# A change to a kernel

A Trainium2 kernel in Tile for eight cores. Each change is traced through the code before it is run; then its result is given, and at the end why.

## The inputs

From the reference program:

~~~python
D_MODEL = 1024
BATCH = 1
SEQ = 1024
DEPTH = 1
N_ATTN_HEADS = 8
HEAD_DIM = 64
ATTN_WIDTH = N_ATTN_HEADS * HEAD_DIM
N_CONV_GROUPS = 8
CONV_GROUP_DIM = 64
CONV_WIDTH = N_CONV_GROUPS * CONV_GROUP_DIM
CONV_KSIZE = 3
D_FF = 2816
Q_BLOCK = 128
N_SUBLAYERS = 3
N_MOD = 3
EPS = 1e-6
FFN_RES_WEIGHT = 0.5
MIX_IN_WIDTH = 3 * CONV_WIDTH + 3 * ATTN_WIDTH + 2 * D_MODEL
kernel_name = "hybrid_shortconv_stickbreaking_macaron_block"
_drawn_inputs = setup_float32
def setup_float32(seed: int = 0) -> dict:
    key = jax.random.key(0)
    ks = jax.random.split(key, 24)
    f32 = jnp.float32
    L, D = DEPTH, D_MODEL
    def nrm(k, shape, s):
        return jax.random.normal(k, shape, f32) * s
    return {
        "x": nrm(ks[0], (BATCH, SEQ, D), 1.0),
        "c": nrm(ks[1], (BATCH, D), 1.0),
        "w_ada": nrm(ks[2], (L, D, N_SUBLAYERS * N_MOD * D), 0.5 * D ** -0.5),
        "b_ada": nrm(ks[3], (L, N_SUBLAYERS * N_MOD * D), 0.02),
        "norm1_g": 1.0 + nrm(ks[4], (L, D), 0.02),
        "ffn1_w_gu": nrm(ks[5], (L, D, 2 * D_FF), D ** -0.5),
        "ffn1_w_down": nrm(ks[6], (L, D_FF, D), D_FF ** -0.5),
        "norm2_g": 1.0 + nrm(ks[7], (L, D), 0.02),
        "w_mix_in": nrm(ks[8], (L, D, MIX_IN_WIDTH), D ** -0.5),
        "b_merge": nrm(ks[9], (L, 2, D), 0.02),
        "conv_w": nrm(ks[10], (L, CONV_KSIZE, CONV_WIDTH), CONV_KSIZE ** -0.5),
        "w_conv_out": nrm(ks[11], (L, CONV_WIDTH, D), CONV_WIDTH ** -0.5),
        "w_attn_out": nrm(ks[12], (L, ATTN_WIDTH, D), ATTN_WIDTH ** -0.5),
        "w_out": nrm(ks[13], (L, D, D), D ** -0.5),
        "norm3_g": 1.0 + nrm(ks[14], (L, D), 0.02),
        "ffn2_w_gu": nrm(ks[15], (L, D, 2 * D_FF), D ** -0.5),
        "ffn2_w_down": nrm(ks[16], (L, D_FF, D), D_FF ** -0.5),
        "final_g": 1.0 + nrm(ks[17], (D,), 0.02),
    }
def setup_float32(seed=0):
    import zlib
    import numpy as np
    out = dict(_drawn_inputs(seed))
    spreads = {}
    factors = {'norm1_g': 8.0,
     'norm2_g': 7.217,
     'b_merge': 8.0,
     'norm3_g': 64.0,
     'final_g': 8.093,
     'w_attn_out': 3.04}
    for name, (base, spread) in spreads.items():
        noise = np.random.default_rng([zlib.crc32(name.encode()), seed]).standard_normal(out[name].shape)
        drawn = base * np.exp(spread * noise) if base else spread * noise
        out[name] = __import__('jax').numpy.asarray(drawn.astype(out[name].dtype))
    for name, factor in factors.items():
        out[name] = (out[name] * factor).astype(out[name].dtype)
    return out
def setup_inputs():
    return {k: jnp.asarray(v).astype(jnp.bfloat16) for k, v in setup_float32(0).items()}
~~~

## The kernel

This version passes the check below. Parts that the changes do not touch are left out, as marked.

~~~python
import concourse.bass as bass
import concourse.tile as tile
from concourse import mybir
BF = mybir.dt.bfloat16
F32 = mybir.dt.float32
ALU = mybir.AluOpType
AF = mybir.ActivationFunctionType
AX = mybir.AxisListType
GROUPS = [list(range(8))]
ALL = ("core_a", "core_b", "hbm")
P = 128
H = 64
EPS = 1e-6
HS = 2816 // 8
HT = ((0, 128), (128, 128), (256, 96))
# ... lines 16 to 24 left out
def kernel(tc, ins, outs):
# ... lines 26 to 29 left out
    def load(out, in_, depth=0, eng=None):
        i = (eng or nc.sync).dma_start(out=out, in_=in_)
        if depth:
# ... lines 33 to 36 left out
            paced.append(i)
        return i
    with (
        tc.sbuf_pool(name="wp", bufs=1) as wp,
        tc.sbuf_pool(name="ap", bufs=1) as ap,
        tc.sbuf_pool(name="sp", bufs=3) as sp,
        tc.psum_pool(name="pb", bufs=4) as pb,
        tc.psum_pool(name="pa", bufs=2) as pa,
    ):
        def b1(name, shape=None, dt=F32):
            return pb.tile(shape or [P, 512], dt, name=name, tag="b1")
        def b2(name):
            return pa.tile([P, 1024], F32, name=name, tag="b2")
# ... lines 50 to 53 left out
        wada = wp.tile([P, 9216], BF, name="wada", tag="Wg")
        load(wada[:, 0:2048], ins["w_ada"][0, :, 0:2048])
        vec = ap.tile([P, P], BF, name="vec")
        load(vec[0:72, :], ins["b_ada"][0, :].rearrange("(j p) -> j p", p=P))
        for i, nm in enumerate(("norm1_g", "norm2_g", "norm3_g")):
            load(vec[72 + 8 * i:80 + 8 * i, :], ins[nm][0, :].rearrange("(j p) -> j p", p=P))
        load(vec[96:112, :], ins["b_merge"][0, :, :].rearrange("t (j p) -> (t j) p", p=P), eng=nc.gpsimd)
        load(vec[112:124, :], ins["conv_w"][0, :, :].rearrange("t (j p) -> (t j) p", p=P), eng=nc.gpsimd)
        fgr = ap.tile([8, P], BF, name="fgr")
        load(fgr[:], ins["final_g"][:].rearrange("(j p) -> j p", p=P), eng=nc.gpsimd)
        def load_gu(nm, tag, depth=0):
            w = wp.tile([P, 8, 2, HS], BF, name=nm + "_s", tag=tag)
# ... lines 66 to 69 left out
        def load_dn(nm, tag, depth=0):
            w = wp.tile([P, 3, 1024], BF, name=nm + "_s", tag=tag)
# ... lines 72 to 76 left out
        D = 3
        wgu1 = load_gu("ffn1_w_gu", "wgu1")
# ... lines 79 to 81 left out
        ident = ap.tile([P, P], BF, name="ident")
        nc.gpsimd.memset(ident[:], 0.0)
        nc.gpsimd.affine_select(out=ident[:], in_=ident[:], pattern=[[-1, P]], compare_op=ALU.not_equal,
# ... lines 85 to 87 left out
        epst = ap.tile([P, 1], F32, name="epst")
        nc.vector.memset(epst[:], EPS)
        ones = ap.tile([P, P], BF, name="ones")
        nc.vector.memset(ones[:], 1.0)
        neg1 = ap.tile([P, P], BF, name="neg1")
        nc.vector.memset(neg1[:], -1.0)
        zer = ap.tile([P, P], BF, name="zer")
        nc.vector.memset(zer[:], 0.0)
        cact = ap.tile([P, 1], F32, name="cact")
        nc.scalar.activation(cact[:], craw[:], AF.Silu)
        chl = ap.tile([P, 2], BF, name="chl")
        nc.vector.tensor_copy(chl[:, 0:1], cact[:])
        nc.vector.tensor_tensor(chl[:, 1:2], cact[:], chl[:, 0:1], ALU.subtract)
        psv = b1("psv", [P, P], BF)
        nc.tensor.transpose(psv[:, 0:124], vec[0:124, :], ident[0:124, 0:124])
        vecT = ap.tile([P, 124], F32, name="vecT")
        nc.vector.tensor_copy(vecT[:], psv[:, 0:124])
        mod = ap.tile([P, 72], F32, name="mod")
        def ada(lo, hi, tag):
            n = hi - lo
            ps = b1("psada" + tag)
            for j in range(lo, hi):
                nc.tensor.matmul(ps[:, 2 * (j - lo):2 * (j - lo) + 2], lhsT=wada[:, j * P:(j + 1) * P], rhs=chl[:],
                                 start=True, stop=True)
            mine = ap.tile([P, n], F32, name="mine" + tag)
            nc.vector.tensor_reduce(mine[:], ps[:, 0:2 * n].rearrange("p (n t) -> p n t", t=2), AX.X, ALU.add)
            every = ap.tile([P, 8, n], F32, name="every" + tag)
            with tc.collective(replica_groups=GROUPS, shared_outs=[every[:]], sems=1, stream="ada" + tag) as cc:
                (recv,) = cc.sems
                inc = cc.remote_dma_broadcast_einops(every[:], mine[:], remote_sem=recv, repeat="R p f -> S p R f")
                cc.wait_inc(recv, inc, acquire=[every[:]])
            red = ap.tile([P, n], F32, name="red" + tag)
            nc.vector.tensor_reduce(red[:], every[:].rearrange("p r f -> p f r"), AX.X, ALU.add)
            nc.vector.tensor_tensor(mod[:, lo:hi], red[:], vecT[:, lo:hi], ALU.add)
        def gscale(i):
            gs = ap.tile([P, 8], F32, name="gs%d" % i)
            nc.vector.scalar_tensor_tensor(gs[:], in0=mod[:, 24 * i + 8:24 * i + 16], scalar=1.0,
                                           in1=vecT[:, 72 + 8 * i:80 + 8 * i], op0=ALU.add, op1=ALU.mult)
            return gs
        def gate_half(i):
            gh = ap.tile([P, 8], F32, name="gh%d" % i)
            nc.vector.tensor_scalar(gh[:], mod[:, 24 * i + 16:24 * i + 24], 0.5, None, ALU.mult)
            return gh
        ada(0, 16, "a")
        gs1 = gscale(0)
        junk = sp.tile([P, 1024], BF, name="junk", tag="w2", bufs=2)
        ssq = ap.tile([P, 1], F32, name="ssq")
        nc.scalar.activation(junk[:], xr[:], AF.Square, accum_out=ssq[:])
        ms = ap.tile([P, 1], F32, name="ms")
        nc.vector.tensor_scalar(ms[:], ssq[:], 1.0 / 1024, EPS, ALU.mult, ALU.add)
        inv1 = ap.tile([P, 1], F32, name="inv1")
        nc.gpsimd.tensor_tensor(inv1[:], ms[:], nhalf[:], ALU.pow)
        xn = ap.tile([P, 1024], BF, name="xn", tag="t1")
        nc.vector.tensor_scalar(xn[:], xr[:], inv1[:, 0:1], None, ALU.mult)
        xnT = ap.tile([P, 8, P], BF, name="xnT", tag="t2")
        pst = b1("pst", [P, 1024], BF)
        for d in range(8):
            nc.tensor.transpose(pst[:, d * P:(d + 1) * P], xn[:, d * P:(d + 1) * P], ident[:])
        xnf = xnT[:].rearrange("p a b -> p (a b)")
        nc.vector.tensor_copy(xnf[:, 0:512], pst[:, 0:512])
        nc.scalar.copy(xnf[:, 512:1024], pst[:, 512:1024])
        xT = ap.tile([P, 8, P], BF, name="xT")
        pst2 = b1("pst2", [P, 1024], BF)
        for d in range(8):
            nc.tensor.transpose(pst2[:, d * P:(d + 1) * P], xr[:, d * P:(d + 1) * P], ident[:])
        nc.scalar.copy(xT[:].rearrange("p a b -> p (a b)"), pst2[:])
        def gather(src, dst, n, chunks, name):
            m = 8 // chunks
            with tc.collective(replica_groups=GROUPS, shared_outs=[dst[:, n, :, :, :]], sems=chunks, stream=name) as cc:
                incs = []
                for i in range(chunks):
                    s = slice(i * m, (i + 1) * m)
                    incs.append(cc.remote_dma_broadcast_einops(
                        dst[:, n, s, :, :], src[:, s, n * H:(n + 1) * H], remote_sem=cc.sems[i],
                        repeat="R p k f -> S p k R f"))
                for i in range(chunks):
                    cc.wait_inc(cc.sems[i], incs[i], acquire=[dst[:, n, i * m:(i + 1) * m, :, :]])
        xna = ap.tile([P, 2, 8, 8, H], BF, name="xna", tag="A2")
        for n in range(2):
            gather(xnT, xna, n, 4, "xg%d" % n)
        for n in range(2):
# ... lines 169 to 184 stand in the diff
                for d in range(8):
                    pd = b1("pd")
# ... lines 187 to 243 stand in the diff
            load(wcv[:, k, :], wmi[:, k, 0:1536], D)
        wqk = wp.tile([P, 8, 1024], BF, name="wqk", tag="Wqkv_a")
        for k in range(8):
            load(wqk[:, k, :], wmi[:, k, 1536:2560], D)
        wv = wp.tile([P, 8, 512], BF, name="wv", tag="Wqkv_b")
        for k in range(0, 8, 2):
            load(wv[:, k:k + 2, :], wmi[:, k:k + 2, 2560:3072], D)
        wgt = wp.tile([P, 8, 2048], BF, name="wgt", tag="Wg")
        for g in range(2):
            for k in range(8):
                load(wgt[:, k, g * 1024:(g + 1) * 1024], wmi[:, k, 3072 + g * 1024:4096 + g * 1024], D)
        woo = ap.tile([P, 2, 4, 1024], BF, name="woo", tag="A2")
        wco, wao = woo[:, 0, :, :], woo[:, 1, :, :]
        for w, nm in ((wco, "w_conv_out"), (wao, "w_attn_out")):
            src = ins[nm][0, :, :].rearrange("(k p) n -> p k n", p=P)
            for k in range(4):
                load(w[:, k, :], src[:, k, :], D)
        wout = [wp.tile([P, 4, 1024], BF, name="wout0", tag="wgu1"), wp.tile([P, 4, 1024], BF, name="wout1", tag="wd1")]
        src = ins["w_out"][0, :, :].rearrange("(k p) n -> p k n", p=P)
        for k in range(8):
            load(wout[k // 4][:, k % 4, :], src[:, k, :], D)
        wgu2 = load_gu("ffn2_w_gu", "Wqkv_a", D)
        wd2 = load_dn("ffn2_w_down", "Wqkv_b", D)
        tri = ap.tile([P, P], BF, name="tri")
        nc.gpsimd.affine_select(out=tri[:], in_=neg1[:], pattern=[[-1, P]], compare_op=ALU.is_gt,
                                fill=0.0, base=0, channel_multiplier=1)
        maskn = ap.tile([P, P], BF, name="maskn")
        nc.gpsimd.affine_select(out=maskn[:], in_=zer[:], pattern=[[1, P]], compare_op=ALU.is_gt,
                                fill=NEG, base=0, channel_multiplier=-1)
        psf = b1("psf", [P, 8], BF)
        nc.tensor.transpose(psf[:], fgr[:], ident[0:8, 0:8])
        fgT = ap.tile([P, 8], F32, name="fgT")
        nc.vector.tensor_copy(fgT[:], psf[:])
        hsel = ap.tile([P, 2], F32, name="hsel")
        nc.vector.memset(hsel[:], 0.0)
        nc.vector.memset(hsel[0:64, 0:1], 1.0)
# ... lines 280 to 318 stand in the diff
        for k in range(8):
            nc.tensor.matmul(pv[:], lhsT=u2[:, k, :], rhs=wv[:, k, :], start=k == 0, stop=k == 7)
        vs = ap.tile([P, 8, 64], BF, name="vs")
        nc.vector.tensor_copy(vs[:].rearrange("p a b -> p (a b)"), pv[:])
        qt = ap.tile([P, 8, P], BF, name="qt", tag="t0")
        kt = ap.tile([P, 8, P], BF, name="kt", tag="t1")
        vh = ap.tile([P, 8, 64], BF, name="vh")
        with tc.collective(replica_groups=GROUPS, shared_outs=[qt[:], kt[:], vh[:]], sems=3, stream="qkv") as cc:
            incs = []
            for i, (dst, src) in enumerate(((kt, qks[:, 1, :, :, :]), (qt, qks[:, 0, :, :, :]), (vh, vs[:]))):
                s = src.rearrange("p c t f -> p (c t) f") if i < 2 else src
# ... lines 330 to 344 stand in the diff
        vv = ap.tile([P, 8, 2, 64], BF, name="vv")
        for i in range(2):
            nc.vector.tensor_copy(vv[:, :, i, :], vh[:])
        def banks(lo):
            return [(a, b) for a, b in ((lo, 512), (max(lo, 512), 1024)) if a < b]
        def segs(lo):
            return [(lo, lo + P)] + banks(lo + P)
# ... lines 352 to 364 stand in the diff
            for a, b in segs(lo):
                diag = a == lo
                nc.tensor.matmul(ps[:, a:b], lhsT=kz[:, lo:lo + P], rhs=qf[:, a:b], start=True, stop=not diag)
                if diag:
                    nc.tensor.matmul(ps[:, a:b], lhsT=ident[:], rhs=maskn[:], start=False, stop=True)
            spf = sp.tile([P, 1024], F32, name="spf", tag="spf", bufs=2)
            nc.scalar.activation(spf[:, lo:1024], ps[:, lo:1024], AF.Softplus, scale=0.125)
            nc.vector.scalar_tensor_tensor(dt(j, lo, 1024), in0=ps[:, lo:1024], scalar=0.125, in1=spf[:, lo:1024],
                                           op0=ALU.mult, op1=ALU.subtract)
            nc.gpsimd.tensor_copy(spt(j, lo, 1024), spf[:, lo:1024])
            if j > 0:
# ... lines 376 to 381 stand in the diff
        for j in range(7, -1, -1):
            lo = j * P
            ps = b2("pe")
            for a, b in segs(lo):
                nc.tensor.matmul(ps[:, a:b], lhsT=ident[:], rhs=dt(j, a, b), start=True, stop=False)
# ... lines 387 to 393 stand in the diff
                nc.tensor.matmul(po[n][:, a - n * 512:b - n * 512], lhsT=vv[:, j, :, :].rearrange("p a b -> p (a b)"),
                                 rhs=at[:, a:b], start=False, stop=j == 0)
        os_ = ap.tile([P, 8, P], BF, name="os_", tag="t2")
        of = os_[:].rearrange("p a b -> p (a b)")
        nc.scalar.copy(of[:, 0:512], po[0][:])
        nc.vector.tensor_copy(of[:, 512:1024], po[1][:])
        og = ap.tile([P, 8, P], BF, name="og", tag="t0")
        with tc.collective(replica_groups=GROUPS, shared_outs=[og[:]], sems=1, stream="og") as cc:
            i0 = cc.remote_dma_broadcast_einops(og[:], os_[:], remote_sem=cc.sems[0], rearrange="R p S f -> S p R f")
            cc.wait_inc(cc.sems[0], i0, acquire=[og[:]])
        og2 = ap.tile([P, 4, P], BF, name="og2")
# ... lines 405 to 411 stand in the diff
            t0 = sp.tile([P, P], F32, name="cv", tag="ccs", bufs=2)
            nc.vector.tensor_scalar(t0[:], vc[:, a, 0:P], vecT[:, 112 + a:113 + a], None, ALU.mult)
            for i in range(1, 3):
# ... lines 415 to 473 stand in the diff
~~~

## The check

Each version is built for the chip and then run in the instruction-level simulator with its race detector on. The run must end, and the outputs must be finite and agree with the reference within bounds. A version can fail by a data race, a semaphore race, a deadlock, NaN or inf, wrong values, a read of memory that it has not written, or a refusal by the build. The simulator fills memory that was never written with NaN and refuses most reads of bytes that still belong to an earlier tile. Tile gives a tile its slot at its first write; tiles of one tag take their slots in the order in which the code first writes them, while other ready work may be reordered; a deadlock over slots is found when the kernel is built.

## Change 1, to the kernel above

~~~diff
--- before.py
+++ after.py
@@ -169,16 +169,23 @@
             for k in range(8):
                 v = xna[:, n, k, :, :].rearrange("p r f -> p (r f)")
                 nc.vector.tensor_scalar(v, v, gs1[:, k:k + 1], mod[:, k:k + 1], ALU.mult, ALU.add)
-        def gate_up(u, wgu, hT, n):
-            for t, (h0, hn) in enumerate(HT):
-                pg, pu = b1("pg"), b1("pu")
-                for g, ps in ((0, pg), (1, pu)):
-                    for k in range(8):
-                        nc.tensor.matmul(ps[0:hn, :], lhsT=wgu[:, k, g, h0:h0 + hn],
-                                         rhs=u[:, n, k, :, :].rearrange("p r f -> p (r f)"), start=k == 0, stop=k == 7)
-                sg = sp.tile([P, 512], F32, name="sg", tag="spf", bufs=2)
-                nc.scalar.activation(sg[0:hn, :], pg[0:hn, :], AF.Silu)
-                nc.vector.tensor_tensor(hT[0:hn, t, n, :], pu[0:hn, :], sg[0:hn, :], ALU.mult)
+        scr = ap.tile([P, 1], F32, name="scr")
+        def table(func, after):
+            nc.scalar.activation(scr[0:after.shape[0], :], after, func, scale=0.0, bias=epst[0:after.shape[0], :])
+        def rows(n):
+            return slice(n * H, (n + 1) * H)
+        def cols(v, m, f):
+            return v.unsqueeze(2).broadcast_to([P, m, f])
+        def gate_up(u, wgu, hT, n, t):
+            h0, hn = HT[t]
+            pg, pu = b1("pg"), b1("pu")
+            for g, ps in ((0, pg), (1, pu)):
+                for k in range(8):
+                    nc.tensor.matmul(ps[0:hn, :], lhsT=wgu[:, k, g, h0:h0 + hn],
+                                     rhs=u[:, n, k, :, :].rearrange("p r f -> p (r f)"), start=k == 0, stop=k == 7)
+            sg = sp.tile([P, 512], F32, name="sg", tag="spf", bufs=2)
+            nc.scalar.activation(sg[0:hn, :], pg[0:hn, :], AF.Silu)
+            nc.vector.tensor_tensor(hT[0:hn, t, n, :], pu[0:hn, :], sg[0:hn, :], ALU.mult)
         def down(hT, wd, recv, n, name):
             with tc.collective(replica_groups=GROUPS, shared_outs=[recv[:, n, :, :, :]], sems=8, stream=name) as cc:
                 incs = []
@@ -187,57 +194,64 @@
                     for t, (h0, hn) in enumerate(HT):
                         nc.tensor.matmul(pd[:], lhsT=wd[0:hn, t, d * P:(d + 1) * P], rhs=hT[0:hn, t, n, :],
                                          start=t == 0, stop=t == 2)
-                    part = sp.tile([P, 8, H], BF, name="part", tag="part", bufs=4)
+                    part = sp.tile([P, 8, H], BF, name="part", tag="part", bufs=8)
                     pf = part[:].rearrange("p a b -> p (a b)")
                     nc.scalar.copy(pf, pd[:])
                     incs.append(cc.remote_dma_broadcast_einops(
                         recv[:, n, d, :, :], part[:], remote_sem=cc.sems[d], rearrange="R p S f -> S p R f"))
                 for d in range(8):
                     cc.wait_inc(cc.sems[d], incs[d], acquire=[recv[:, n, d, :, :]])
-        def rows(n):
-            return slice(n * H, (n + 1) * H)
-        def residual_norm(n, y, h, hprev, gh, inv):
+        def residual(n, recv, h, hprev, gh):
+            sq = sp.tile([P, 8, H], BF, name="sq", tag="sq", bufs=2)
+            for d in range(8):
+                ysum = sp.tile([P, H], F32, name="ysum", tag="ysum", bufs=2)
+                nc.vector.tensor_reduce(ysum[:], recv[:, n, d, :, :].rearrange("p r f -> p f r"), AX.X, ALU.add)
+                nc.vector.scalar_tensor_tensor(h[:, d, rows(n)], in0=ysum[:], scalar=gh[:, d:d + 1],
+                                               in1=hprev[:, d, rows(n)], op0=ALU.mult, op1=ALU.add)
+                if d % 2:
+                    nc.scalar.activation(sq[:, d - 1:d + 1, :], h[:, d - 1:d + 1, rows(n)], AF.Square)
+            return sq
+        def scaled(h, gs, rs):
+            f = rs.stop - rs.start
+            t = sp.tile([P, 8, f], F32, name="hn", tag="w2", bufs=2)
+            nc.vector.tensor_tensor(t[:], h[:, :, rs], cols(gs[:], 8, f), ALU.mult)
+            return t
+        def inverse_rms(sq, inv, rs, after=None):
+            f = rs.stop - rs.start
             pss = b1("pss")
             for d in range(8):
-                nc.vector.scalar_tensor_tensor(h[:, d, rows(n)], in0=y(d), scalar=gh[:, d:d + 1],
-                                               in1=hprev[:, d, rows(n)], op0=ALU.mult, op1=ALU.add)
-                sq = sp.tile([P, H], BF, name="sq", tag="sq")
-                nc.scalar.activation(sq[:], h[:, d, rows(n)], AF.Square)
-                nc.tensor.matmul(pss[:, 0:H], lhsT=ones[:], rhs=sq[:], start=d == 0, stop=d == 7)
-            rt = sp.tile([P, H], F32, name="rt", tag="rt", bufs=1)
-            nc.scalar.activation(rt[:], pss[:, 0:H], AF.Sqrt, scale=1.0 / 1024, bias=epst[:])
-            nc.vector.reciprocal(inv[:, rows(n)], rt[:])
-        def summed(recv, n):
-            def y(d):
-                ysum = sp.tile([P, H], F32, name="ysum", tag="ysum", bufs=2)
-                nc.vector.tensor_reduce(ysum[:], recv[:, n, d, :, :].rearrange("p r f -> p f r"), AX.X, ALU.add)
-                return ysum[:]
-            return y
-        def modulated(n, h, inv, gs, i, u):
-            t = sp.tile([P, 8, H], F32, name="hn", tag="w2", bufs=2)
-            nc.vector.tensor_tensor(t[:], h[:, :, rows(n)], inv[:, rows(n)].unsqueeze(1).broadcast_to([P, 8, H]), ALU.mult)
-            for d in range(8):
-                sc, sh = gs[:, d:d + 1], mod[:, 24 * i + d:24 * i + d + 1]
-                if d % 8 < 5:
-                    nc.vector.tensor_scalar(u[:, d, rows(n)], t[:, d, :], sc, sh, ALU.mult, ALU.add)
-                else:
-                    nc.scalar.activation(u[:, d, rows(n)], t[:, d, :], AF.Identity, scale=sc, bias=sh)
+                nc.tensor.matmul(pss[:, 0:f], lhsT=ones[:], rhs=sq[:, d, :], start=d == 0, stop=d == 7)
+            rt = sp.tile([P, H], F32, name="rt", tag="rt", bufs=2)
+            nc.scalar.activation(rt[:, 0:f], pss[:, 0:f], AF.Sqrt, scale=1.0 / 1024, bias=epst[:])
+            if after is not None:
+                table(after, rt[:, 0:1])
+            nc.vector.reciprocal(inv[:, rs], rt[:, 0:f])
+        def modulated(n, t, inv, i, u, m=4):
+            for c in range(0, 8, m):
+                w = sp.tile([P, m, H], F32, name="mw", tag="ccs", bufs=2)
+                nc.vector.tensor_tensor(w[:], t[:, c:c + m, :], inv[:, rows(n)].unsqueeze(1).broadcast_to([P, m, H]), ALU.mult)
+                nc.vector.tensor_tensor(u[:, c:c + m, rows(n)], w[:], cols(mod[:, 24 * i + c:24 * i + c + m], m, H), ALU.add)
         h1 = ap.tile([P, 8, P], F32, name="h1", tag="hA")
         u2 = ap.tile([P, 8, P], BF, name="u2", tag="umod")
         inv2 = ap.tile([P, P], F32, name="inv2")
         hT1 = ap.tile([P, 3, 2, 512], BF, name="hT1", tag="hT")
         recv1 = ap.tile([P, 2, 8, 8, H], BF, name="recv1", tag="A4")
-        gate_up(xna, wgu1, hT1, 0)
+        for t in range(3):
+            gate_up(xna, wgu1, hT1, 0, t)
         ada(16, 72, "b")
         gh1, gh2, gh3 = gate_half(0), gate_half(1), gate_half(2)
         gs2, gs3 = gscale(1), gscale(2)
         down(hT1, wd1, recv1, 0, "d10")
-        gate_up(xna, wgu1, hT1, 1)
-        residual_norm(0, summed(recv1, 0), h1, xT, gh1, inv2)
-        modulated(0, h1, inv2, gs2, 1, u2)
+        sq = residual(0, recv1, h1, xT, gh1)
+        gate_up(xna, wgu1, hT1, 1, 0)
+        hs = scaled(h1, gs2, rows(0))
+        inverse_rms(sq, inv2, rows(0), AF.Silu)
+        modulated(0, hs, inv2, 1, u2)
+        gate_up(xna, wgu1, hT1, 1, 1)
+        gate_up(xna, wgu1, hT1, 1, 2)
+        table(AF.Sqrt, hT1[0:96, 2, 1, 0:1])
         down(hT1, wd1, recv1, 1, "d11")
-        residual_norm(1, summed(recv1, 1), h1, xT, gh1, inv2)
-        modulated(1, h1, inv2, gs2, 1, u2)
+        sq = residual(1, recv1, h1, xT, gh1)
         wmi = ins["w_mix_in"][0, :, :].rearrange("(k p) n -> p k n", p=P)
         wcv = wp.tile([P, 8, 1536], BF, name="wcv", tag="Wconv")
         for k in range(8):
@@ -280,39 +294,42 @@
         nc.vector.memset(hsel[64:128, 1:2], 1.0)
         hmask = ap.tile([P, 1], F32, name="hmask")
         nc.vector.tensor_copy(hmask[:], hsel[:, bass.ds(pidv % 2, 1)])
-        hb = ap.tile([P, 16], F32, name="hb")
-        nc.vector.tensor_scalar(hb[:], vecT[:, 96:112], 0.5, None, ALU.mult)
-        def mixin(w, c0, cnt, n, name):
-            ps = b1(name, [P, cnt, H])
+        def mixin(ps, w, c0, cnt, n, first=True):
             for c in range(cnt):
                 for k in range(8):
                     nc.tensor.matmul(ps[:, c, :], lhsT=w[:, k, c0 + c * P:c0 + (c + 1) * P],
-                                     rhs=u2[:, k, rows(n)], start=k == 0, stop=k == 7)
+                                     rhs=u2[:, k, rows(n)], start=first and k == 0, stop=k == 7)
             return ps
         vc = ap.tile([P, 4, P + 2], F32, name="vc")
         cbs = ap.tile([P, 4, P], F32, name="cbs")
         def conv_in(n):
-            pcc = mixin(wcv, 512, 8, n, "pcc")
+            pcc = mixin(b1("pcc", [P, 8, H]), wcv, 512, 8, n)
             ccs = sp.tile([P, 4, H], F32, name="ccs", tag="ccs", bufs=2)
             nc.scalar.copy(ccs[:], pcc[:, 0:4, :])
             nc.vector.tensor_tensor(vc[:, :, 2 + n * H:2 + (n + 1) * H], pcc[:, 4:8, :], ccs[:], ALU.mult)
-            pcb = mixin(wcv, 0, 4, n, "pcb")
+            pcb = mixin(b1("pcb", [P, 4, H]), wcv, 0, 4, n)
             nc.scalar.copy(cbs[:, :, rows(n)], pcb[:])
-        th = [ap.tile([P, 8, P], F32, name="tg%d" % g) for g in range(2)]
+        th = ap.tile([P, 16, P], F32, name="th")
         def gates(n):
+            pgt = b2("pgt").rearrange("p (c f) -> p c f", f=H)
             for g in range(2):
-                pgt = mixin(wgt, g * 1024, 8, n, "pgt")
-                for c in range(8):
-                    nc.scalar.activation(th[g][:, c, rows(n)], pgt[:, c, :], AF.Tanh, scale=0.5,
-                                         bias=hb[:, g * 8 + c:g * 8 + c + 1])
+                nc.tensor.matmul(pgt[:, g * 8:(g + 1) * 8, :], lhsT=vec[0:124, :],
+                                 rhs=cols2(ident[0:124, 96 + 8 * g:104 + 8 * g]), start=True, stop=False)
+                mixin(pgt[:, g * 8:(g + 1) * 8, :], wgt, g * 1024, 8, n, first=False)
+            return nc.scalar.activation(th[:, :, rows(n)], pgt, AF.Tanh, scale=0.5)
+        def cols2(v):
+            return v.unsqueeze(2).broadcast_to([124, 8, H])
         qks = ap.tile([P, 2, 4, 2, P], BF, name="qks", tag="hB")
         def qk_in(n):
-            pqk = mixin(wqk, 0, 8, n, "pqk")
+            pqk = mixin(b1("pqk", [P, 8, H]), wqk, 0, 8, n)
             v = pqk[:].rearrange("p (g c) f -> p g c f", g=2)
             nc.scalar.copy(qks[:, :, :, 0, rows(n)], v)
             nc.vector.tensor_copy(qks[:, :, :, 1, rows(n)], v)
         conv_in(0)
         qk_in(0)
+        hs = scaled(h1, gs2, rows(1))
+        inverse_rms(sq, inv2, rows(1), AF.Tanh)
+        modulated(1, hs, inv2, 1, u2, 8)
         gates(0)
         qk_in(1)
         pv = b1("pv")
@@ -330,15 +347,8 @@
                 incs.append(cc.remote_dma_broadcast_einops(dst[:], s, remote_sem=cc.sems[i], rearrange="R p S f -> S p R f"))
             for i, dst in enumerate((kt, qt, vh)):
                 cc.wait_inc(cc.sems[i], incs[i], acquire=[dst[:]])
-        conv_in(1)
-        hal = ap.tile([P, 4, 2], F32, name="hal")
-        nc.vector.tensor_copy(hal[:], vc[:, :, P:P + 2])
-        halo = ap.tile([P, 9, 8], F32, name="halo")
-        nc.vector.memset(halo[:, 0, :], 0.0)
-        with tc.collective(replica_groups=GROUPS, shared_outs=[halo[:, 1:9, :]], sems=1, stream="halo") as cc:
-            i0 = cc.remote_dma_broadcast_einops(halo[:, 1:9, :], hal[:].rearrange("p a b -> p (a b)"),
-                                                remote_sem=cc.sems[0], repeat="R p f -> S p R f")
-            cc.wait_inc(cc.sems[0], i0, acquire=[halo[:, 1:9, :]])
+        gates(1)
+        table(AF.Softplus, th[:, 0, H:H + 1])
         qf = qt[:].rearrange("p r f -> p (r f)")
         kz = ap.tile([P, 1024], BF, name="kz", tag="t2")
         nc.vector.tensor_scalar(kz[:], kt[:].rearrange("p r f -> p (r f)"), hmask[:, 0:1], None, ALU.mult)
@@ -352,13 +362,13 @@
         tris = ap.tile([P, 8192], BF, name="tris", tag="A4")
         spo = [sum(1024 - i * P for i in range(j)) - j * P for j in range(8)]
         sao = [4608 + sum(896 - i * P for i in range(j)) - (j + 1) * P for j in range(7)]
-        dts = ap.tile([P, 4608], BF, name="dts", tag="hT")
+        att = wp.tile([P, 4608 + 4 * 1024], BF, name="att", tag="Wg")
         def spt(j, a, b):
             return tris[:, spo[j] + a:spo[j] + b]
         def sall(j, a, b):
             return tris[:, sao[j] + a:sao[j] + b]
         def dt(j, a, b):
-            return dts[:, spo[j] + a:spo[j] + b]
+            return att[:, spo[j] + a:spo[j] + b]
         for j in range(7, -1, -1):
             lo = j * P
             ps = b2("pz")
@@ -376,6 +386,16 @@
                 nc.vector.tensor_copy(sall(j - 1, lo, lo + P), spt(j, lo, lo + P))
                 if j < 7:
                     nc.vector.tensor_tensor(sall(j - 1, lo + P, 1024), sall(j, lo + P, 1024), spt(j, lo + P, 1024), ALU.add)
+        table(AF.Exp, spf[:, 0:1])
+        conv_in(1)
+        hal = ap.tile([P, 4, 2], F32, name="hal")
+        nc.vector.tensor_copy(hal[:], vc[:, :, P:P + 2])
+        halo = ap.tile([P, 9, 8], F32, name="halo")
+        nc.vector.memset(halo[:, 0, :], 0.0)
+        with tc.collective(replica_groups=GROUPS, shared_outs=[halo[:, 1:9, :]], sems=1, stream="halo") as cc:
+            i0 = cc.remote_dma_broadcast_einops(halo[:, 1:9, :], hal[:].rearrange("p a b -> p (a b)"),
+                                                remote_sem=cc.sems[0], repeat="R p f -> S p R f")
+            cc.wait_inc(cc.sems[0], i0, acquire=[halo[:, 1:9, :]])
         po = [b1("po0"), b1("po1")]
         for n in range(2):
             nc.tensor.matmul(po[n][:], lhsT=zer[:], rhs=qf[:, n * 512:(n + 1) * 512], start=True, stop=False)
@@ -387,7 +407,7 @@
                 if a > lo:
                     nc.tensor.matmul(ps[:, a:b], lhsT=neg1[:], rhs=sall(j, a, b), start=False, stop=False)
                 nc.tensor.matmul(ps[:, a:b], lhsT=tri[:], rhs=spt(j, a, b), start=False, stop=True)
-            at = sp.tile([P, 1024], BF, name="at", tag="part", bufs=4)
+            at = att[:, 4608 + (j % 4) * 1024:5632 + (j % 4) * 1024]
             nc.scalar.activation(at[:, lo:1024], ps[:, lo:1024], AF.Exp)
             for a, b in banks(lo):
                 n = a // 512
@@ -405,7 +425,6 @@
         ogv = og[:].rearrange("p (a t) f -> p a t f", t=2)
         nc.vector.tensor_copy(og2[0:64, :, :], ogv[0:64, :, 0, :])
         nc.vector.tensor_copy(og2[64:128, :, :], ogv[64:128, :, 1, :])
-        gates(1)
         nc.vector.tensor_copy(vc[:, :, 0:2], halo[:, bass.ds(pidv, 1), :].rearrange("p o (a b) -> p (o a) b", a=4))
         yc = ap.tile([P, 4, P], BF, name="yc")
         for a in range(4):
@@ -415,59 +434,126 @@
                 nc.vector.scalar_tensor_tensor(t0[:], in0=vc[:, a, i:P + i], scalar=vecT[:, 112 + 4 * i + a:113 + 4 * i + a],
                                                in1=t0[:], op0=ALU.mult, op1=ALU.add)
             nc.vector.tensor_tensor(yc[:, a, :], cbs[:, a, :], t0[:], ALU.mult)
-        def outproj(w, y, n, name):
-            ps = b1(name, [P, 8, H])
-            for d in range(8):
+        def outproj(w, y, n, d0, name):
+            ps = b1(name, [P, 4, H])
+            for d in range(4):
                 for k in range(4):
-                    nc.tensor.matmul(ps[:, d, :], lhsT=w[:, k, d * P:(d + 1) * P], rhs=y[:, k, rows(n)],
+                    nc.tensor.matmul(ps[:, d, :], lhsT=w[:, k, (d0 + d) * P:(d0 + d + 1) * P], rhs=y[:, k, rows(n)],
                                      start=k == 0, stop=k == 3)
             return ps
-        def gated(t, ps, n):
-            nc.vector.scalar_tensor_tensor(t[:, :, rows(n)], in0=t[:, :, rows(n)], scalar=1.0, in1=ps[:],
-                                           op0=ALU.add, op1=ALU.mult)
+        def gated(g, d0, ps, n):
+            t = th[:, 8 * g + d0:8 * g + d0 + 4, rows(n)]
+            nc.vector.scalar_tensor_tensor(t, in0=t, scalar=1.0, in1=ps[:], op0=ALU.add, op1=ALU.mult)
         for n in range(2):
-            gated(th[0], outproj(wco, yc, n, "pya"), n)
+            for d0 in (0, 4):
+                gated(0, d0, outproj(wco, yc, n, d0, "pya"), n)
         h2 = ap.tile([P, 8, P], F32, name="h2", tag="hB")
         inv3 = ap.tile([P, P], F32, name="inv3")
         u3 = ap.tile([P, 8, P], BF, name="u3", tag="t0")
         u3a = wp.tile([P, 2, 8, 8, H], BF, name="u3a", tag="Wconv")
         mg = ap.tile([P, 8, P], BF, name="mg", tag="t1")
+        def merged(n, d0):
+            gated(1, d0, outproj(wao, og2, n, d0, "pyb"), n)
+            nc.vector.tensor_tensor(mg[:, d0:d0 + 4, rows(n)], th[:, d0:d0 + 4, rows(n)], th[:, 8 + d0:12 + d0, rows(n)], ALU.add)
+        def mixed(n, d0, sq):
+            pw = b1("pw", [P, 4, H])
+            for d in range(d0, d0 + 4):
+                for k in range(8):
+                    nc.tensor.matmul(pw[:, d - d0, :], lhsT=wout[k // 4][:, k % 4, d * P:(d + 1) * P],
+                                     rhs=mg[:, k, rows(n)], start=k == 0, stop=k == 7)
+            w = sp.tile([P, 4, H], F32, name="rw", tag="ccs", bufs=2)
+            nc.vector.tensor_tensor(w[:], pw[:], cols(gh2[:, d0:d0 + 4], 4, H), ALU.mult)
+            nc.vector.tensor_tensor(h2[:, d0:d0 + 4, rows(n)], w[:], h1[:, d0:d0 + 4, rows(n)], ALU.add)
+            nc.scalar.activation(sq[:, d0:d0 + 4, :], h2[:, d0:d0 + 4, rows(n)], AF.Square)
         for n in range(2):
-            gated(th[1], outproj(wao, og2, n, "pyb"), n)
-            nc.vector.tensor_tensor(mg[:, :, rows(n)], th[0][:, :, rows(n)], th[1][:, :, rows(n)], ALU.add)
-            pw = b1("pw", [P, 8, H])
-            for d in range(8):
-                for k in range(8):
-                    nc.tensor.matmul(pw[:, d, :], lhsT=wout[k // 4][:, k % 4, d * P:(d + 1) * P],
-                                     rhs=mg[:, k, rows(n)], start=k == 0, stop=k == 7)
-            residual_norm(n, lambda d: pw[:, d, :], h2, h1, gh2, inv3)
-            modulated(n, h2, inv3, gs3, 2, u3)
-            gather(u3, u3a, n, 4, "ug%d" % n)
+            for d0 in (0, 4):
+                merged(n, d0)
+        table(AF.Sqrt, mg[:, 0, 0:1])
+        sqs = [sp.tile([P, 8, H], BF, name="sq", tag="sq", bufs=2) for n in range(2)]
+        mixed(0, 0, sqs[0])
+        mixed(0, 4, sqs[0])
+        hs = scaled(h2, gs3, rows(0))
+        mixed(1, 0, sqs[1])
+        inverse_rms(sqs[0], inv3, rows(0))
+        modulated(0, hs, inv3, 2, u3)
+        gather(u3, u3a, 0, 4, "ug0")
+        mixed(1, 4, sqs[1])
+        hs = scaled(h2, gs3, rows(1))
+        inverse_rms(sqs[1], inv3, rows(1), AF.Silu)
+        modulated(1, hs, inv3, 2, u3)
+        gather(u3, u3a, 1, 4, "ug1")
         hT2 = ap.tile([P, 3, 2, 512], BF, name="hT2", tag="hT")
         recv2 = ap.tile([P, 2, 8, 8, H], BF, name="recv2", tag="A4")
         h3 = ap.tile([P, 8, P], F32, name="h3", tag="hA")
         inv4 = ap.tile([P, P], F32, name="inv4")
         oT = ap.tile([P, 8, P], BF, name="oT", tag="t2")
-        oall = wp.tile([H, 2, 8, 1024], BF, name="oall", tag="Wg")
-        outv = outs[0][0, :, :].rearrange("(r n p) d -> n p r d", n=2, p=H)
-        def finish(n):
-            residual_norm(n, summed(recv2, n), h3, h2, gh3, inv4)
-            for d in range(8):
-                nc.vector.scalar_tensor_tensor(oT[:, d, rows(n)], in0=h3[:, d, rows(n)], scalar=fgT[:, d:d + 1],
-                                               in1=inv4[:, rows(n)], op0=ALU.mult, op1=ALU.mult)
+        oall = [wp.tile([H, 8, 1024], BF, name="oall0", tag="Wg"), wp.tile([32, 8, 1024], BF, name="oall1", tag="wgu1"),
+                wp.tile([32, 8, 1024], BF, name="oall2", tag="Wqkv_a")]
+        outv = outs[0][0, :, :].rearrange("(r p) d -> p r d", p=P)
+        def write_out(i, hf, rs):
+            f = rs.stop - rs.start
+            nc.vector.tensor_tensor(oT[:, :, rs], hf[:], inv4[:, rs].unsqueeze(1).broadcast_to([P, 8, f]), ALU.mult)
             pt = b1("pt", [P, 1024], BF)
             for d in range(8):
-                nc.tensor.transpose(pt[0:H, d * P:(d + 1) * P], oT[:, d, rows(n)], ident[:])
+                nc.tensor.transpose(pt[0:f, d * P:(d + 1) * P], oT[:, d, rs], ident[:])
             orow = sp.tile([H, 1024], BF, name="orow", tag="w2", bufs=2)
-            nc.vector.tensor_copy(orow[:, 0:512], pt[0:H, 0:512])
-            nc.scalar.copy(orow[:, 512:1024], pt[0:H, 512:1024])
-            with tc.collective(replica_groups=GROUPS, shared_outs=[oall[:, n, :, :]], sems=1, stream="out%d" % n) as cc:
-                i0 = cc.remote_dma_broadcast_einops(oall[:, n, :, :], orow[:], remote_sem=cc.sems[0], repeat="R p f -> S p R f")
-                cc.wait_inc(cc.sems[0], i0, acquire=[oall[:, n, :, :]])
-            nc.sync.dma_start(out=outv[n], in_=oall[:, n, :, :])
-        gate_up(u3a, wgu2, hT2, 0)
+            nc.vector.tensor_copy(orow[0:f, 0:512], pt[0:f, 0:512])
+            nc.scalar.copy(orow[0:f, 512:1024], pt[0:f, 512:1024])
+            with tc.collective(replica_groups=GROUPS, shared_outs=[oall[i][:]], sems=1, stream="out%d" % i) as cc:
+                i0 = cc.remote_dma_broadcast_einops(oall[i][:], orow[0:f, :], remote_sem=cc.sems[0], repeat="R p f -> S p R f")
+                cc.wait_inc(cc.sems[0], i0, acquire=[oall[i][:]])
+            nc.sync.dma_start(out=outv[rs], in_=oall[i][:])
+        def down4(q, name, between):
+            rv = recv2[:, 1, :, :, :].rearrange("p d r f -> p (d r f)")[:, q * 2048:(q + 1) * 2048]
+            rv = rv.rearrange("p (c r e f) -> p c r e f", c=4, r=8, e=2)
+            with tc.collective(replica_groups=GROUPS, shared_outs=[rv], sems=4, stream=name) as cc:
+                incs = []
+                for c in range(4):
+                    pd = b1("pd")
+                    for e in range(2):
+                        d = 2 * c + e
+                        for t, (h0, hn) in enumerate(HT):
+                            nc.tensor.matmul(pd[:, e * 256:(e + 1) * 256], lhsT=wd2[0:hn, t, d * P:(d + 1) * P],
+                                             rhs=hT2[0:hn, t, 1, :].rearrange("p (r f) -> p r f", f=H)[:, :, q * 32:(q + 1) * 32],
+                                             start=t == 0, stop=t == 2)
+                    part = sp.tile([P, 8, 2, 32], BF, name="part", tag="part", bufs=8)
+                    nc.scalar.copy(part[:], pd[:].rearrange("p (e r f) -> p r e f", e=2, r=8))
+                    incs.append(cc.remote_dma_broadcast_einops(
+                        rv[:, c, :, :, :], part[:], remote_sem=cc.sems[c], rearrange="R p S e f -> S p R e f"))
+                    between(c)
+                for c in range(4):
+                    cc.wait_inc(cc.sems[c], incs[c], acquire=[rv[:, c, :, :, :]])
+            return rv
+        def reduce4(q, rv, c, sq):
+            ys = b1("ys", [P, 2, 32])
+            rs = slice(H + q * 32, H + (q + 1) * 32)
+            for r in range(8):
+                nc.tensor.matmul(ys[:].rearrange("p a b -> p (a b)"), lhsT=ident[:], rhs=rv[:, c, r, :, :].rearrange("p e f -> p (e f)"),
+                                 start=r == 0, stop=r == 7)
+            for e in range(2):
+                d = 2 * c + e
+                nc.vector.scalar_tensor_tensor(h3[:, d, rs], in0=ys[:, e, :], scalar=gh3[:, d:d + 1],
+                                               in1=h2[:, d, rs], op0=ALU.mult, op1=ALU.add)
+            nc.scalar.activation(sq[:, 2 * c:2 * c + 2, :], h3[:, 2 * c:2 * c + 2, rs], AF.Square)
+        for t in range(3):
+            gate_up(u3a, wgu2, hT2, 0, t)
         down(hT2, wd2, recv2, 0, "d20")
-        gate_up(u3a, wgu2, hT2, 1)
-        finish(0)
-        down(hT2, wd2, recv2, 1, "d21")
-        finish(1)
+        sq = residual(0, recv2, h3, h2, gh3)
+        gate_up(u3a, wgu2, hT2, 1, 0)
+        hf = scaled(h3, fgT, rows(0))
+        inverse_rms(sq, inv4, rows(0), AF.Silu)
+        gate_up(u3a, wgu2, hT2, 1, 1)
+        write_out(0, hf, rows(0))
+        gate_up(u3a, wgu2, hT2, 1, 2)
+        table(AF.Sqrt, hT2[0:96, 2, 1, 0:1])
+        sq4 = [sp.tile([P, 8, 32], BF, name="sq4", tag="sq", bufs=2) for q in range(2)]
+        ra = down4(0, "d21a", lambda c: None)
+        rb = down4(1, "d21b", lambda c: reduce4(0, ra, c, sq4[0]))
+        for q, rv in ((0, ra), (1, rb)):
+            rs = slice(H + q * 32, H + (q + 1) * 32)
+            if q:
+                for c in range(4):
+                    reduce4(1, rb, c, sq4[1])
+            hf = scaled(h3, fgT, rs)
+            inverse_rms(sq4[q], inv4, rs)
+            write_out(1 + q, hf, rs)
~~~

### Trace

1. The diff, hunk by hunk.
 - Hunk 1: adds `scr` and `table`, `rows`, `cols`; `gate_up` takes `t`.
 - Hunk 2: `part` gets 8 buffers of 1 KiB. `residual_norm` splits into `residual`, `scaled`, `inverse_rms`, `modulated` (tags sq, ysum, w2, rt, ccs; bank pss). The FFN1 order changes.
 - Hunk 3: `hb` goes, `th` becomes one [P,16,P] tile, and `gates` uses a two-bank `pgt` with the bias added by matmul. The norm of half 1 moves after `qk_in(0)`.
 - Hunks 4 to 8: `gates(1)` moves up; `conv_in(1)` and the halo exchange move behind the softplus loop. `dts` and `at` become slices of `att` (tag Wg).
 - Hunk 9: output projections go in four-block pieces, with `mixed`, `down4`, `reduce4`, `write_out` and three `oall` tiles (tags Wg, wgu1, Wqkv_a).

2. `table`: with `scale=0.0, bias=epst` the function sees EPS, provided `after` is finite. The sources are `hT1[0:96, 2, 1, 0:1]` and `hT2[0:96, 2, 1, 0:1]` (each written by its `gate_up(..., 1, 2)` over 96 partitions), `rt[:, 0:1]`, `th[:, 0, H:H + 1]` (column 64, written by `gates(1)`), `spf[:, 0:1]` (j=0 has lo=0, so column 0 is written) and `mg[:, 0, 0:1]`. All are written under those names earlier. Silu, Sqrt, Softplus, Exp and Tanh are all finite at 1e-6. `scr` is never read.

3. Norm arithmetic. `scaled` forms h*gs; `modulated` multiplies by inv and adds `mod[:, 24 * i + c:24 * i + c + m]`. The old form was (h*inv)*gs + mod[24i+d], which is the same value. In `residual`, Squares run at d=1,3,5,7 and cover pairs 0-1 to 6-7, so all of `sq` is written before `inverse_rms` reads `sq[:, d, :]`. For half 1, `sq` from `residual(1, ...)` is not rebound in any printed line before `inverse_rms(sq, inv2, rows(1), AF.Tanh)`.

4. Does anything read u2 half 1 too early? `conv_in(0)`, `qk_in(0)` and `gates(0)` read `rows(0)`. `qk_in(1)`, `pv`, `gates(1)` and `conv_in(1)` come after `modulated(1, ..., 8)`. Closed.

5. `gates`. The bias matmul has lhsT `vec[0:124, :]` and rhs `ident[0:124, 96+8g:104+8g]` broadcast to [124,8,64]. Output (p, c, f) is vec[96+8g+c, p], which is b_merge. Rows 0 to 123 are loaded: 72, 24, 16 and 12 rows. `start=True` covers all 512 columns of one bank, leaving its bits set; `mixin(..., first=False)` then adds 64 columns per c, k=0..7. The Trainium skill (PSUM) says a matmul without the first flag adds where the bit is set, so no later start wipes the bias. g=1 uses the second bank of the 4 KiB tile. Tanh of 0.5*(x+b) equals the old 0.5x with bias 0.5b.

6. Pool order in tag Wg: wada, wgt, att, oall0. The first `att` write is `dt(7, ...)`; the last wgt read, in `gates(1)`, precedes it. Had `gates(1)` stayed after attention, its wgt reads would have kept att from its slot; the move closes that. dt ends at spo[7]+1024 = 4608, where `at` begins. j=7 uses block 3, j=6 block 2, j=3 block 3 again, j=0 block 0 ending at 5632; the reused block is an ordinary tracked write-after-read. Reads start at lo, as the Exp write does. oall0 is first written after the last `at` read.

7. Other tags. wgu1 holds wgu1, wout0, oall1; the last wout0 read is in `mixed(1, 4)`. Wqkv_a holds wqk, wgu2, oall2; the last wgu2 read is `gate_up(..., 1, 2)`, before out2. Tag sq, two slots: residual 0, residual 1, sqs0, sqs1, residual of recv2, sq4[0], sq4[1]; each reuse follows the `inverse_rms` of its predecessor. Tag w2 takes junk, then hn tiles, and from `hf` on alternates hn and orow, and no third live tile waits on a later one. b1 has 4 banks and b2 2 x 2 banks, 8 in all; po0 and po1 hold two, and their loop takes no further b1.

8. Moved `conv_in(1)`: it fills vc columns 66 to 129 and `hal` takes columns 128 and 129 afterwards. Row 0 of `halo` is memset and rows 1 to 8 come from the collective before `bass.ds(pidv, 1)`. wcv stays until u3a, later in the code.

9. `down4`: recv2[:, 1] flattens to 4096 elements per partition; q takes 2048, viewed 4x8x2x32. pd column e*256 + r*32 + f goes to part[r, e, f], and the broadcast puts rank R's 64 elements in `rv[:, c, R]`. The second `start=True` (e=1) clears bits of the bank, but group e=0 is finished and its data stays. The rhs is [hn,8,32] against a 256-column output: the counts agree, and no printed line shows a rank check.

10. `reduce4` inside the open d21b collective: could cores wait in a circle? Each core issues all four d21a sends before d21b, and these need hT2, wd2 and part slots and nothing of d21b, so ra arrives whatever d21b does. There are eight part slots, four per call. ys sums eight ranks through identity; h3 and sq4 are written for both d of each c. For q=1 all four c are reduced before `scaled`.

11. Output: `outv[rs]` is token r*128+p for p in 0..63, 64..95, 96..127, matching transposed rows of f = 64, 32, 32. All 128 rows per rank are written once. `mixed` and `gated` take one PSUM input each.

12. Space, as far as printed. Growth: wgu1 11264 to 16384 (+5120), sq 384 to 2048 (+1664), ccs +2048, rt +256; hT falls 9216 to 6144 (-3072), `hb` leaves. `part` stays at 8192. Net is about +5950 bytes.
 Totals after: wp 106496; sp 8192+4096+8192+2048+512+512+4096 = 27648; ap about 85900 if xr has its own 2048, or 2048 less if xr shares a tag. That gives about 218000 to 220000, against 229376 active. The Trainium skill (SBUF) gives about 208 KiB, 212992, after the descriptor scratch, which this exceeds. The version before sums to 212050 or 214100 on the same two readings, so the second reading would already exceed 212992 in a passing kernel. The tile `xr` is in left-out lines and the build's carveout is not printed, so the limit in force is not settled here. This is the open risk.

13. Weighing. No fault in values, slots, banks or collectives survives steps 2 to 11. The riskiest new access is `att` in wgt's slot, closed by `gates(1)` standing before `dt(7, ...)`. The remaining doubt is a refusal for space, followed by the matmul rank in step 9. The forecast is a pass, with a build refusal as the chief alternative.

Verdict before the run: it passes the check (chance of passing: 64 in 100).

### Result

The version was refused by the build.

~~~text
ValueError: Not enough space for pool "sp" with 27 kb per partition, max_allocated=0 in MemoryType.SB. There was 21.84375 kb per partition left
Pool allocated at kernel.py:49
~~~

## Trying a fix

Step 12 named this risk. The message's 27 kb is its 27648 bytes for `sp`; 21.84375 kb is 22368, so 5280 are missing. `oall1` widens tag wgu1 by 5120, and `m=8` widens ccs by 2048. `oall1` fits Wconv's 24576 behind `u3a`; `m=4` returns the rest.

~~~diff
--- before.py
+++ after.py
@@ -330,5 +330,5 @@
         hs = scaled(h1, gs2, rows(1))
         inverse_rms(sq, inv2, rows(1), AF.Tanh)
-        modulated(1, hs, inv2, 1, u2, 8)
+        modulated(1, hs, inv2, 1, u2)
         gates(0)
         qk_in(1)
@@ -488,5 +488,5 @@
         inv4 = ap.tile([P, P], F32, name="inv4")
         oT = ap.tile([P, 8, P], BF, name="oT", tag="t2")
-        oall = [wp.tile([H, 8, 1024], BF, name="oall0", tag="Wg"), wp.tile([32, 8, 1024], BF, name="oall1", tag="wgu1"),
+        oall = [wp.tile([H, 8, 1024], BF, name="oall0", tag="Wg"), wp.tile([32, 8, 1024], BF, name="oall1", tag="Wconv"),
                 wp.tile([32, 8, 1024], BF, name="oall2", tag="Wqkv_a")]
         outv = outs[0][0, :, :].rearrange("(r p) d -> p r d", p=P)
~~~

Tag wgu1 returns to 11264 bytes and ccs to 2048, so 7168 bytes come free against 5280 missing, leaving 1888. `oall1` is first written after the last `u3a` read in `gate_up(u3a, wgu2, hT2, 1, 2)`, so the shared slot closes no circle. Two four-block passes give the same values. A race or a slot deadlock that the space refusal hid is the remaining risk, and it is moderate. Chance of passing: 80 in 100.

The patched version stopped with an error in the simulator.

~~~text
concourse.bass_interp.WorkerFailure: Worker process crashed during simulation: 1 (exit code 1), 2 (exit code 1), 3 (exit code 1), 4 (exit code 1), 5 (exit code 1), 6 (exit code 1), 7 (exit code 1), 8 (exit code 1)
Worker 1 raised RuntimeError: I-990: start=False matmul into pgt_980 outside an open accumulation group in that PSUM bank (none started, already stopped, or the data belongs to another group): missing start=True?
(The other workers' errors are in this exception's `raised`, and on stderr.)
~~~

### A second try, on top of the first

The space refusal is gone and a fault it hid shows. The message says that a `start=False` matmul into `pgt_980` found no open accumulation group in its bank. In `gates`, one bias matmul with `start=True, stop=False` opens a group over a bank's 512 columns. `mixin(..., first=False)` stops at `k=7` of every `c`, so `c=0` closes the group; `c=1, k=0` then comes with `start=False`. That is eight stops for one start, which step 5 missed by following bits alone. The try gives each 64-column block its own start and stop. Moving the bias matmul into `mixin`, before each block's `k` loop, gives both over the same columns. `po` opens once and stops only at `j == 0`, so it stays.

~~~diff
--- before.py
+++ after.py
@@ -295,9 +295,12 @@
         hmask = ap.tile([P, 1], F32, name="hmask")
         nc.vector.tensor_copy(hmask[:], hsel[:, bass.ds(pidv % 2, 1)])
-        def mixin(ps, w, c0, cnt, n, first=True):
+        def mixin(ps, w, c0, cnt, n, bias=None):
             for c in range(cnt):
+                if bias is not None:
+                    nc.tensor.matmul(ps[:, c:c + 1, :], lhsT=vec[0:124, :],
+                                     rhs=cols2(ident[0:124, bias + c:bias + c + 1]), start=True, stop=False)
                 for k in range(8):
                     nc.tensor.matmul(ps[:, c, :], lhsT=w[:, k, c0 + c * P:c0 + (c + 1) * P],
-                                     rhs=u2[:, k, rows(n)], start=first and k == 0, stop=k == 7)
+                                     rhs=u2[:, k, rows(n)], start=bias is None and k == 0, stop=k == 7)
             return ps
         vc = ap.tile([P, 4, P + 2], F32, name="vc")
@@ -314,10 +317,8 @@
             pgt = b2("pgt").rearrange("p (c f) -> p c f", f=H)
             for g in range(2):
-                nc.tensor.matmul(pgt[:, g * 8:(g + 1) * 8, :], lhsT=vec[0:124, :],
-                                 rhs=cols2(ident[0:124, 96 + 8 * g:104 + 8 * g]), start=True, stop=False)
-                mixin(pgt[:, g * 8:(g + 1) * 8, :], wgt, g * 1024, 8, n, first=False)
+                mixin(pgt[:, g * 8:(g + 1) * 8, :], wgt, g * 1024, 8, n, bias=96 + 8 * g)
             return nc.scalar.activation(th[:, :, rows(n)], pgt, AF.Tanh, scale=0.5)
         def cols2(v):
-            return v.unsqueeze(2).broadcast_to([124, 8, H])
+            return v.unsqueeze(2).broadcast_to([124, 1, H])
         qks = ap.tile([P, 2, 4, 2, P], BF, name="qks", tag="hB")
         def qk_in(n):
~~~

Every block of `pgt` is now a closed group of nine matmuls, the bias and `k` 0 to 7. A later start clears only bits, and the finished blocks keep their data, as in the older `mixin`. The sum is unchanged, and 16 bias matmuls replace two in each call of `gates`; no space is added. A fault further on in the attention or `down4` could still be hidden, since the simulation stopped here. Chance of passing: 82 in 100.

The patched version passed the check.

The run confirms that giving each 64-column block its own start and stop ends the group refusal, and that no further fault shows; the version was not run on a chip. The patch cures both faults for the check. It gives up the eight-block `modulated` pass, the `wgu1` place of `oall1` and the bias matmul over a whole bank. A single late stop was not tried. No second place with this slip is printed.

## Why change 1 failed

The build's rule is that same-tag tiles share slots of the largest size, times `bufs`, and the pools together must fit. The SBUF page of the Trainium skill gives about 208 KiB as usable. Before the change, `oall` sat in the 32768-byte Wg slot that `wgt` needs anyway. Neither size edit alone is enough: 5120 or 2048 bytes against 5280.

The simulator's rule for matmuls like those in `gates` is that one with `start=False` needs an open group in its bank, and a stop closes it. Before the change every 64-column block of `mixin` started and stopped its own group, and the bias came in through the Tanh.

The PSUM page says that `last_mm` has no observable effect on trn2, so by that page the bits stay set after an early stop and the old sums would still add up. The second fault is one of the simulator's group bookkeeping, separate from the space refusal. By that page the last patch therefore leaves the sums on trn2 as they were and only satisfies the simulator.

On a chip. The build refuses this version, so no program exists and nothing reaches a chip.

The trace in hindsight. Step 12 found the right bytes and drew the wrong conclusion: "so the limit in force is not settled here". Both its readings put the new version above the 212992 bytes given as usable. It set that aside because one reading of the passing kernel, 214100, was above it too.

It also names the larger reading first and then lists the smaller sum first, so its "second reading" is unclear. The 214100 belongs to `xr` with its own 2048 bytes; 212050 belongs to the shared tag and fits. A passing predecessor thus favours the shared reading, with about 940 bytes spare by the trace's sums, or about 670 by the 5280 missing in the message, against growth of about 5950. Step 13 then ranked the refusal below a pass.

Step 5 was right that the bits keep the bias, and stopped there. It listed `k=0..7` for each `c` without noting that `stop=k == 7` comes eight times after one start. Step 13's "No fault in values, slots, banks or collectives survives" therefore passed over the second fault.

To carry over. When a tile moves to another tag, recompute that slot's maximum times its buffers, and compare the growth with the slack of the passing version against the usable 208 KiB. If the passing version rules out one reading of an unprinted size, drop that reading and keep the limit. When a matmul is put in front of a loop as its start, count the stops as well: in the simulator a group that its start opened ends at its first stop, so the stop belongs on the last matmul of the group.
